# A change to a kernel

A Trainium2 kernel in raw Bass. Each change is traced through the code before it is run; then its result is given, and at the end why.

## The inputs

From the reference program:

~~~python
D_MODEL = 1024
BATCH = 1
SEQ = 1024
DEPTH = 1
DEC_BATCH = 8
DEC_SEQ = 4
PAST_LEN = 8192
PAGE_SIZE = 128
N_META = 16
N_BRANCH = 4
N_HEADS = 4
BRANCH_W = D_MODEL // N_BRANCH
HEAD_V = BRANCH_W // N_HEADS
HGRN_DK = HEAD_V
RWKV_N = HEAD_V
GLA_DK = HEAD_V // 2
MLSTM_DK = HEAD_V // 2
RWKV_W_LORA = D_MODEL // 16
RWKV_A_LORA = D_MODEL // 16
RWKV_G_LORA = D_MODEL // 8
RWKV_LN_EPS = 64e-5
GLA_GATE_RANK = 16
GLA_GATE_TAU = 16.0
CONV_W = 4
D_FF = 4 * D_MODEL
CHUNK = 64
EPS = 1e-6
HG_SIZES = (N_HEADS * HGRN_DK, N_HEADS * HGRN_DK, BRANCH_W, BRANCH_W)
RW_SIZES = (BRANCH_W, BRANCH_W, BRANCH_W, RWKV_W_LORA, RWKV_A_LORA, RWKV_G_LORA)
GL_SIZES = (N_HEADS * GLA_DK, N_HEADS * GLA_DK, BRANCH_W, GLA_GATE_RANK, BRANCH_W)
ML_SIZES = (2 * N_HEADS * MLSTM_DK, BRANCH_W, N_HEADS, N_HEADS, BRANCH_W)
RW_W = sum(RW_SIZES)
IN_SIZES = (sum(HG_SIZES), RW_W, sum(GL_SIZES), sum(ML_SIZES), N_BRANCH * D_MODEL)
IN_COLS = sum(IN_SIZES)
~~~

The reference program's inputs, by name, type and shape:

~~~text
x_prompt: float32 [1, 1024, 1024]
x_sample: float32 [8, 4, 1024]
state_hgrn: float32 [1, 8, 4, 64, 64]
state_rwkv: float32 [1, 8, 4, 64, 64]
state_rwkv_shift: float32 [1, 8, 1024]
state_gla: float32 [1, 8, 4, 32, 64]
state_mlstm_c: float32 [1, 8, 4, 32, 64]
state_mlstm_n: float32 [1, 8, 4, 32]
state_mlstm_m: float32 [1, 8, 4]
state_mlstm_conv: float32 [1, 8, 3, 256]
meta_tokens: float32 [16, 1024]
norm_mix: float32 [1, 1024]
norm_mlp: float32 [1, 1024]
norm_final: float32 [1024]
w_in: float32 [1, 1024, 7704]
hgrn_lb: float32 [1, 256]
hgrn_norm: float32 [1, 256]
rwkv_mu: float32 [1, 1024]
rwkv_w0: float32 [1, 256]
rwkv_w_up: float32 [1, 64, 256]
rwkv_a0: float32 [1, 256]
rwkv_a_up: float32 [1, 64, 256]
rwkv_g_up: float32 [1, 128, 256]
rwkv_k_k: float32 [1, 256]
rwkv_k_a: float32 [1, 256]
rwkv_r_k: float32 [1, 256]
rwkv_ln_w: float32 [1, 256]
rwkv_ln_b: float32 [1, 256]
gla_gate_up: float32 [1, 16, 128]
gla_gate_b: float32 [1, 128]
gla_norm: float32 [1, 256]
mlstm_conv_w: float32 [1, 4, 256]
mlstm_conv_b: float32 [1, 256]
mlstm_i_b: float32 [1, 4]
mlstm_f_b: float32 [1, 4]
mlstm_norm: float32 [1, 256]
w_branch: float32 [1, 4, 256, 1024]
w_out: float32 [1, 1024, 1024]
w_up: float32 [1, 1024, 4096]
w_down: float32 [1, 4096, 1024]
~~~

## The kernel

This version passes the check below. Parts that the changes do not touch are left out, as marked.

~~~python
import numpy as np
import concourse.bass as bass
from concourse import mybir
from contextlib import ExitStack
F32 = mybir.dt.float32
U8 = mybir.dt.uint8
ALU = mybir.AluOpType
ACT = mybir.ActivationFunctionType
AX = mybir.AxisListType
D, META, SEQ, NSEQ, DSEQ, FF = 1024, 16, 1024, 8, 4, 4096
P = 128
NP = META + SEQ
NT = NP + NSEQ * DSEQ
GRP = 358
W = 3 * GRP
TILES = NT // P
LASTW = NT - TILES * P
TAIL = NP - TILES * P
SEGS = 1 + NSEQ
KD = D // P
EPS, LN_EPS = 1e-6, 64e-5
DECAY = float(np.exp(-0.5))
HALVES = [1, 2, 4, 8, 16, 32, 64]
LHALVES = [1, 2, 4, 8]
BIG = 1e30
DEPTH = 1
O_HG, O_RW, O_GL, O_ML, O_GATE = 0, 1024, 2048, 2832, 3608
ML_T = [O_ML, O_ML + 128, O_ML + 520, O_ML + 648]
ML_V = [O_ML + 256, O_ML + 384]
GL_T = [O_HG, O_HG + 128, O_HG + 256, O_HG + 384, O_HG + 768, O_HG + 896,
        O_GL, O_GL + 128, O_GL + 528, O_GL + 656]
GL_V = [O_HG + 512, O_HG + 640, O_GL + 256, O_GL + 384]
RW_T = [O_RW + 128 * j for j in range(8)]
SMALL = [(O_GL + 512, 16, 0), (O_ML + 512, 4, 32), (O_ML + 516, 4, 64)]
COLS = {}
# ... lines 36 to 40 left out
NCOLS = sum(n for _, n in COLS.values())
def constants():
# ... lines 43 to 45 left out
    def pair(h):
        return ((s // (2 * h)) == (t // (2 * h))) & (s % (2 * h) < h) & (t % (2 * h) >= h)
    lv = [pair(h) for h in HALVES]
    ll = [pair(h) & same for h in LHALVES]
    f = {
        "eps": np.tile(np.array([[EPS, LN_EPS]]), (P, 1)),
# ... lines 52 to 56 left out
        "keep": np.tile((np.where(np.arange(W) < NP, np.arange(W) % P,
                                  (np.arange(W) - NP) % DSEQ) != 0)[None], (P, 1)),
        "ind_t": np.tile((np.arange(SEGS)[:, None] == seg[None, :LASTW])[None], (P, 1, 1)),
# ... lines 60 to 72 left out
SEMAPHORES = """
    act_step banks_free0 banks_free1 chunk_done0 chunk_done1 chunk_loaded0 chunk_loaded1 consts
    conv_ready dn_ready down0 down1 down_used0 down_used1 dve_step gl_att gl_ds gl_dsu gl_e
    gl_f gl_go gl_kh gl_kt gl_ln gl_o gl_on gl_ot gl_qk gl_qx gl_s gl_sq gl_vx gl_x
    gl_z gl_zz ht_ready mix_ready ml_att ml_bc ml_conv
    ml_copied ml_ds ml_dsu ml_e ml_gbd ml_go ml_if ml_kh ml_kt ml_ln ml_mt ml_o ml_on
    ml_ot ml_pre ml_qx ml_rows ml_s ml_sc ml_silu ml_sq ml_vx ml_x out phase
    rstd ml_ms ml_rs gl_ms gl_rs rw_ms rw_rs select_turn weights_hi hn_ready split0 split1 parts act_sq act_spilled0 act_spilled1 act_back zeroed states_final states_in gl_third gl_dk gl_qe gt_free gt_done gt_sent z0 z1 pz sig mul0 mul1 mix_add rw_copied rw_ds rw_dsu rw_ex rw_ex_used rw_go rw_hs rw_kkr rw_kt rw_kv rw_lev
    rw_lor rw_lora rw_m rw_m1 rw_mix rw_n rw_on rw_ot rw_pre rw_qx rw_r rw_rhs rw_s rw_sq rw_t rw_u
    rw_us rw_vx rw_w rw_wlx rw_y rw_yc shift_ready small sq_ready spilled sq_used wb0 wb1 wb_used0
    wb_used1 wga ws x0 x1 x2 x3 res_back act_hi act_parts act_used xr xr_ready y_out y_ready
""".split()
GL_ATT = [0, 2, 4, 1, 3, 6, 5, 7]
class Steps:
    def __init__(self, eng, sem):
        self.eng, self.sem, self.n, self.i = eng, sem, 0, None
    def did(self, ins):
        ins.then_inc(self.sem, 1)
        self.n += 1
    def settle(self):
        if self.i is None:
            self.eng.wait_ge(self.sem, self.n)
        else:
            self.eng.wait_ge(self.sem, self.i * self.per + self.n)
    def enter(self, i, per):
        self.i, self.per, self.start = i, per, self.n
    def leave(self, times):
        assert self.n - self.start == self.per, (self.n - self.start, self.per)
        self.n, self.i = self.start + self.per * times, None
def build(nc, A, OUT, fcols, ucols, fdim, udim):
    ctx = ExitStack()
    with ctx:
        def sb(name, cols, dt=F32):
            return ctx.enter_context(nc.sbuf_tensor(name, [P, cols], dt))
        def sb_twice(name, cols):
            with nc.sbuf_tensor(name + "_parts", [P, cols], mybir.dt.float32r) as parts:
                pass
            return sb(name, cols), parts
        sems = {name: ctx.enter_context(nc.semaphore(name)) for name in SEMAPHORES}
        def S(name):
            return sems[name]
        (HT, HT_R), (OT, OT_R) = ([x[:, :].rearrange("p (k t) -> p k t", k=KD) for x in sb_twice(name, KD * W)]
                                  for name in ("HT", "OT"))
        CF, CF_R = sb_twice("CF", fdim)
        CU = sb("CU", udim, U8)
        CC = sb("CC", NCOLS)
        WGA = sb("WGA", P)
        RING, RING_R = (x[:, :].rearrange("p (u k c) -> p u k c", u=2, k=8) for x in sb_twice("RING", 2 * 8 * P))
        PSt = ctx.enter_context(nc.psum_tensor("PS", [P, 8 * 512], F32))
        def PS(b, lo=0, hi=512):
            return PSt[:, b * 512 + lo:b * 512 + hi]
        NA = (nc.sbuf_usable_end - nc.sbuf_base) // 4 - 16
        with nc.sbuf_tensor("MIX_parts", [P, KD * W], mybir.dt.float32r) as MIX_R:
            with nc.sbuf_tensor("between", [P, KD * W], F32):
                with nc.sbuf_tensor("HN_parts", [P, KD * W], mybir.dt.float32r) as HNH_R:
                    with nc.sbuf_tensor("ACT_parts", [P, 3 * W], mybir.dt.float32r) as ACT_R:
                        pass
        AR = sb("AR", NA)
        MIX_R, HNH_R = (x[:, :].rearrange("p (k t) -> p k t", k=KD) for x in (MIX_R, HNH_R))
        def const(name, rows=P):
            o, n = fcols[name]
            return CF[0:rows, o:o + n]
        def mask8(name, k, rows=P):
            o, n = ucols[name]
            w = {"lv": P, "lvt": P, "ll": LASTW, "llt": LASTW}[name]
            return CU[0:rows, o + k * w:o + (k + 1) * w]
        def col(name, j=0, rows=P, lo=0):
            o, _ = COLS[name]
            return CC[lo:rows, o + j:o + j + 1]
        ZS = CF[:, fcols["bd_ml"][0]:fcols["bd_ml"][0] + W]
        class Arena:
            def __init__(self, at=0):
                self.at = at
            def take(self, pattern=None, rows=P, **dims):
                n = 1
                for v in dims.values():
                    n *= v
                o = self.at
                self.at += n
                assert self.at <= NA, (self.at, NA)
                x = AR[0:rows, o:o + n]
                if len(dims) > 1:
                    names = " ".join(dims)
                    x = x.rearrange(f"p ({names}) -> p {names}", **dims)
                return x
        EPS_COL = {EPS: slice(0, 1), LN_EPS: slice(1, 2)}
        ident, ones, keep = const("ident"), const("ones"), const("keep")
        bd2 = const("bd_gl")[:, 0:P]
        def cols3(b):
            return PSt[:, b * 512:(b + 3) * 512].rearrange("p (g c) -> p g c", g=3)[:, :, 0:GRP]
        def half(x, h, second):
            names = " ".join("abc"[:len(x.shape) - 2])
            y = x.rearrange(f"p {names} (n t) -> p {names} n t", t=2 * h)
            return y[(slice(None),) * (len(y.shape) - 1) + (slice(h, 2 * h) if second else slice(0, h),)]
        def row3(x):
            return x.rearrange("p (g c) -> p g c", g=3)
        def bc(x, shape):
            return x.to_broadcast(shape)
        a = Arena()
        GA = a.take(c=W)
        KEEPTO = a.at
        a = Arena(KEEPTO)
        XT = a.take(k=KD, t=W)
        SQB = a.take(u=2, t=W)
        RST = a.take(t=W)
        WS = a.take(k=KD, c=68)
        CUF = a.take(c=udim)
        a = Arena(KEEPTO)
        RI, RF, RT, RB, RM, RNG, RG, RSC, RKH = (a.take(rows=4, c=W) for _ in range(9))
        a.at = max(a.at, 0)
        WS_END = KEEPTO + KD * W + 3 * W + KD * 68
        RM0 = a.take(rows=4, c=20)
        FP = a.take(g=2, c=NP + 3 + NSEQ * (DSEQ + 3))
        M4 = a.take(s=4, t=W)
        VA = a.take(t=TILES + 1, h=4, c=65)
        SM = a.take(s=SEGS, c=260)
        EMM = a.take(t=TILES + 1, h=4)
        MC = a.take(s=4, t=P)
        GBD = a.take(rows=4, h=4, t=P)
        GST = a.take(rows=4, t=P)
        MX = a.take(h=4, t=P)
        MQH = a.take(h=4, t=P)
        MATT = a.take(h=4, t=P)
        MKH = a.take(c=P)
        MON = a.take(h=4, c=64)
        MSQ = a.take(h=4, c=64)
        MTMP = a.take(c=260)
        MS = a.take(k=8, h=4)
        MQX = a.take(s=SEGS, t=LASTW)
        MVX = a.take(s=SEGS, c=260)
        MES = a.take(s=SEGS)
        MSL = a.take(n=TILES)
        a = Arena(KEEPTO)
        GQ = a.take(g=3, t=W)
        GK = a.take(g=3, t=W)
        GB0 = a.at
        GB = a.take(g=3, t=W)
        GV = a.take(t=TILES + 1, c=512)
        GX0 = a.at
        GX = a.take(g=3, l=10, t=P)
        GE0 = a.at
        GE = a.take(g=3, l=2, t=P)
        a.at = max(a.at, GE0 + 3 * W)
        GATT = a.take(h=8, t=P)
        GKH = a.take(c=3 * P)
        b = Arena(0)
        GSQ = b.take(h=8, c=64)
        GON = b.take(h=8, c=64)
        GTMP = a.take(c=512)
        GMS = a.take(k=2, h=8)
        SG = a.take(s=SEGS, c=512)
        GES = a.take(g=3, s=SEGS)
        b = Arena(GX0)
        GT = b.take(g=3, t=W)
        GTMPL = Arena(GB0).take(s=SEGS, c=256)
        GXL = Arena(GX0).take(g=3, l=7, t=LASTW)
        b = Arena(GX0 + 3 * 7 * LASTW)
        GVX = b.take(s=SEGS, c=256)
        assert b.at <= GE0
        b = Arena(GE0)
        GL_ = b.take(g=3, t=W)
        b = Arena(GE0)
        GEL = b.take(g=3, l=2, t=LASTW)
        GQX = b.take(g=3, s=SEGS, t=LASTW)
        a = Arena()
        R10 = a.take(s=10, t=W)
        RBV = a.take(g=2, t=W)
        RTMP0 = a.at
        RA = a.take(g=2, t=W)
        RWL = a.take(g=2, t=W)
        RKK = a.take(g=2, t=W)
        RE = a.take(g=2, t=W)
        RX = a.take(g=2, t=W)
        RKP = a.take(g=2, t=W)
        RCS = a.take(g=2, t=TILES)
        REC = a.take(g=2, t=TILES)
        REC2 = a.take(g=2, t=TILES)
        RES = a.take(g=2, s=SEGS)
        SHI = a.take(s=8, q=NSEQ)
        SHO = a.take(s=8, q=SEGS)
        OMK = a.take(g=2)
        RWK = a.take(w=256)
        RGU = a.take(w=256)
        RSTATE = a.take(s=SEGS, c=256)
        RXC = a.take(c=256)
        assert a.at <= NA
        b = Arena(RTMP0)
        RD = b.take(s=8, t=W)
        b = Arena(RTMP0)
        RC = b.take(s=10, t=P)
        RD0 = b.at
        RPB = b.take(h=4, k=2, t=P)
        RPK = b.take(h=4, k=2, t=P)
        RTT = b.take(h=4, t=P)
        RTI = b.take(h=4, t=P)
        RM10 = b.at
        RM1 = b.take(h=4, t=P)
        RKB = b.take(c=512)
        RV = b.take(c=256)
        RRS = b.take(c=256)
        RUS = b.take(c=256)
        RY = b.take(h=4, c=64)
        RMS_ = b.take(k=4, h=4)
        RTM = Arena(b.at).take(c=256)
        RSQ = Arena(RM10).take(h=4, c=64)
        RQX = b.take(k=2, g=2, s=SEGS, t=LASTW)
        RVX = b.take(s=SEGS, c=256)
        RUX = b.take(s=SEGS, c=256)
        RDSL = Arena(RD0).take(s=SEGS, c=P)
        assert b.at <= RTMP0 + 12 * W, b.at - RTMP0 - 12 * W
        a = Arena(0)
        MIX = a.take(k=KD, t=W)
        XR = a.take(k=KD, t=W)
        HNH0 = a.at
        WB = a.take(u=2, k=8, c=P)
        GZ = a.take(u=2, t=W)
        GPR = a.take(u=3, t=W)
# ... lines 290 to 294 left out
        WHI_R = CF_R[:, fcols["bd_gl"][0]:fcols["bd_gl"][0] + 2 * KD * P].rearrange("p (u k c) -> p u k c", u=2, k=KD)
        ACTA = Arena(0).take(k=2 * KD, t=W)
        ACTB = Arena(HNH0).take(k=KD, t=W)
        STG = SQ2
        w0 = fcols["bd_gl"][0] + 2 * KD * P
        AHI_R = [ACT_R[:, 0:W], ACT_R[:, W:2 * W]]
        ALO_R = [ACT_R[:, 2 * W:3 * W], CF_R[:, w0:w0 + W]]
        def act_row(r):
            return ACTA[:, r] if r < 16 else HT[:, r - 16] if r < 24 else ACTB[:, r - 24]
# ... lines 304 to 307 left out
        def barrier(e, k):
            e.drain().then_inc(S("phase"), 1)
            e.wait_ge(S("phase"), 4 * k)
        def pe_chunk(e, u, bank):
            for g in range(3):
                for k in range(KD):
                    last = e.matmul(PS(bank + g, 0, GRP), RING[:, u, k, :], HT[:, k, g * GRP:(g + 1) * GRP],
                                    start=k == 0, stop=k == KD - 1)
            return last
        def pe_pair(e, p, ev):
            for u in range(2):
                e.wait_ge(S(f"chunk_loaded{u}"), (p + 1) * 16)
                e.wait_ge(S(f"banks_free{u}"), ev + 1)
                pe_chunk(e, u, 3 * u).then_inc(S(f"chunk_done{u}"), 1)
        def gate_work(e, n, first_pair, first_tile):
            for u in range(2):
                for g in range(3):
                    c = 3 * u + g
                    if g == 0:
                        e.wait_ge(S(f"chunk_loaded{u}"), (n + first_pair + 1) * 16)
                    e.wait_ge(S("gt_free"), (n + first_tile) * 6 + (c + 1))
                    for k in range(KD):
                        last = e.matmul(PS(6 + c % 2, 0, GRP), RING[:, u, k, :], HT[:, k, g * GRP:(g + 1) * GRP],
                                        start=k == 0, stop=k == KD - 1)
                        if k % 2 and k < KD - 1:
                            yield
                    last.then_inc(S("gt_done"), 1)
                    if g == 2:
                        e.drain().then_inc(S(f"chunk_done{u}"), 1)
                    yield
        def gate_out(e, n, c, first_tile):
            u, g = c // 3, c % 3
            if g == 0:
                e.wait_ge(S("gt_sent"), ((n + first_tile) * 2 + (u + 1)) * 16)
            e.wait_ge(S("gt_done"), (n + first_tile) * 6 + (c + 1))
            e.activation(ZS[:, g * GRP:(g + 1) * GRP], PS(6 + c % 2, 0, GRP), ACT.Copy).then_inc(S("gt_free"), 1)
            if g == 2:
                e.wait_ge(S("gt_free"), (n + first_tile) * 6 + (c + 3))
                e.dma_start(A["gates"][bass.ds(n * 2 + (2 * first_tile + u), 1)].rearrange("o p t -> (o p) t"),
                            ZS).then_inc(S("gt_sent"), 16)
        def steps(work, k):
            for _ in range(k):
                next(work, None)
        def pe_vpair(e, p, ev):
            for u in range(2):
                e.wait_ge(S(f"chunk_loaded{u}"), (p + 1) * 16)
                e.wait_ge(S(f"banks_free{u}"), ev + 1)
                for t in range(TILES + 1):
                    w = P if t < TILES else LASTW
                    o = 3 * u * 512 + t * P
                    for k in range(KD):
                        last = e.matmul(PSt[0:w, o:o + P], HT[:, k, t * P:t * P + w], RING[:, u, k, :],
                                        start=k == 0, stop=k == KD - 1)
                last.then_inc(S(f"chunk_done{u}"), 1)
        def evac(e, u, p, emit, copy_in=None):
            e.wait_ge(S(f"chunk_done{u}"), p + 1)
            emit(3 * u).then_inc(S(f"banks_free{u}"), 1)
        def act_copy(e, out, in_, func=ACT.Copy, **kw):
            return e.activation(out, in_, func, **kw)
        def evac_v(e, u, p, dst, eng_act):
            def emit(b):
                src = PSt[:, b * 512:b * 512 + TILES * P].rearrange("p (t c) -> p t c", t=TILES)
                tail = PSt[0:LASTW, b * 512 + TILES * P:b * 512 + (TILES + 1) * P]
                for t in range(2):
                    o, i = (dst(0), src) if t == 0 else (dst(1), tail)
                    if len(o.shape) - len(i.shape) == 1:
                        i = i.rearrange("p (h c) -> p h c", c=64) if t else i.rearrange("p t (h c) -> p t h c", c=64)
                    if eng_act:
                        last = e.activation(o, i, ACT.Copy)
                    else:
                        last = e.tensor_copy(o, i)
                return last
            evac(e, u, p, emit)
        def rms_pe(e, r, bank=0):
            for k in range(KD):
                e.wait_ge(S("sq_ready"), r * KD + k + 1)
                for g in range(3):
                    last = e.matmul(PS(bank + g, 0, GRP), ones, rms_sq[r][:, k % 2, g * GRP:(g + 1) * GRP],
                                    start=k == 0, stop=k == KD - 1)
                last.then_inc(S("sq_used"), 1)
        def rms_act(e, st, r, rst, src, ready=None, bank=0):
            for k in range(KD):
                if ready is not None:
                    ready(k)
                if k >= 2:
                    e.wait_ge(S("sq_used"), r * KD + k - 1)
                e.activation(rms_sq[r][:, k % 2, :], src[:, k, :], ACT.Square,
                             scale=D ** -0.5).then_inc(S("sq_ready"), 1)
            e.wait_ge(S("sq_used"), (r + 1) * KD)
            rstd(e, st, row3(rst), cols3(bank)).then_inc(S("rstd"), 1)
        def rstd(e, st, out, in_, eps=EPS):
            st.did(e.activation(out, in_, ACT.Ln, bias=const("eps", in_.shape[0])[:, EPS_COL[eps]]))
            st.settle()
            return e.activation(out, out, ACT.Exp, scale=-0.5)
        def exp_ln_table(e):
            e.preload_act_table_set("natural_log_exp_and_others")
        def rms_dve(e, r, rst, src, dst, name, each=None):
            e.wait_ge(S("rstd"), r + 1)
            for k in range(KD):
                ins = e.scalar_tensor_tensor(dst[:, k, :], src[:, k, :], col(name, k), rst, ALU.mult, ALU.mult)
                if each is not None:
                    each(ins)
            return ins
        rms_sq = [SQB, SQ2, SQ3]
        def split_hi(e, hi, x):
            return e.tensor_copy(hi, x)
        def split_lo(e, lo, hi, x):
            return e.tensor_tensor(lo, x, hi.bitcast(F32), ALU.subtract)
        def split_chunk(e, u, p):
            e.wait_ge(S(f"chunk_loaded{u}"), (p + 1) * 16)
            split_hi(e, WHI_R[:, u], RING[:, u]).then_inc(S("weights_hi"), 1)
            e.wait_ge(S("weights_hi"), p * 2 - (2 * P_OUT - u - 1))
            split_lo(e, RING_R[:, u], WHI_R[:, u], RING[:, u]).then_inc(S(f"split{u}"), 1)
        def pe_split_pair(e, p, ev, xhi, xlo, before_second=None):
# ... lines 422 to 434 left out
        P_OUT, P_UP, P_DOWN = 30, 34, 50
        EV_RW = 10
        EV_OUT, EV_UP = 14, 18
# ... lines 438 to 445 left out
            def load(u, p):
                e.dma_start(RING[:, u], A["w_all"][bass.ds(p * 2 + u, 1)].rearrange(
                    "o p k c -> (o p) k c")).then_inc(S(f"chunk_loaded{u}"), 16)
# ... lines 449 to 458 left out
        def pool_program(e):
# ... lines 460 to 464 left out
            e.memset(RM0, 0.0)
            e.memset(FP[:, :, 0:3], 0.0).then_inc(S("zeroed"), 1)
            e.wait_ge(S("zeroed"), 1)
            fdec = FP[:, :, NP + 3:].rearrange("p g (q c) -> p g q c", q=NSEQ)
            for g in range(2):
                e.dma_start(fdec[:, g, :, 0:3], A["conv"][:, g]).then_inc(S("states_in"), 16)
            for h in range(4):
                r = slice(32 * h, 32 * h + 32)
                e.dma_start(SM[r, 1:, h * 65:h * 65 + 64], A["mc"][:, h].rearrange("s k v -> k s v")).then_inc(S("states_in"), 16)
                e.dma_start(SM[r, 1:, h * 65 + 64], A["mn"][:, h].rearrange("s k -> k s")).then_inc(S("states_in"), 16)
            e.dma_start(RM0[:, 12:20], A["mm"].rearrange("s h -> h s")).then_inc(S("states_in"), 16)
            e.wait_ge(S("states_in"), 11 * 16)
            e.wait_ge(S("conv_ready"), 2)
            for g in range(2):
                e.dma_start(OUT["conv_p"][:, g], FP[:, g, NP:NP + 3]).then_inc(S("out"), 16)
                e.dma_start(OUT["conv_s"][:, g], fdec[:, g, :, DSEQ:DSEQ + 3]).then_inc(S("out"), 16)
            e.wait_ge(S("states_final"), 1)
            for h in range(4):
                r = slice(32 * h, 32 * h + 32)
# ... lines 484 to 490 left out
            e.memset(SG, 0.0)
            e.memset(GATT, 0.0).then_inc(S("zeroed"), 1)
            e.wait_ge(S("zeroed"), 2)
            def gl_states(out):
                for h in range(4):
                    r = slice(64 * (h % 2), 64 * (h % 2) + 64)
                    c = (h // 2) * P + (h % 2) * 64
                    q = slice(32 * h, 32 * h + 32)
                    if out:
                        e.dma_start(OUT["hg"][:, h].rearrange("s k v -> k s v"), SG[r, :, c:c + 64]).then_inc(S("out"), 16)
                        e.dma_start(OUT["gl"][:, h].rearrange("s k v -> k s v"), SG[q, :, 256 + 64 * h:320 + 64 * h]).then_inc(S("out"), 16)
                    else:
                        e.dma_start(SG[r, 1:, c:c + 64], A["hg"][:, h].rearrange("s k v -> k s v")).then_inc(S("states_in"), 16)
                        e.dma_start(SG[q, 1:, 256 + 64 * h:320 + 64 * h], A["gl"][:, h].rearrange("s k v -> k s v")).then_inc(S("states_in"), 16)
            gl_states(False)
            e.wait_ge(S("states_final"), 2)
            gl_states(True)
            e.wait_ge(S("out"), 22 * 16)
            barrier(e, 3)
            e.memset(RSTATE, 0.0).then_inc(S("zeroed"), 1)
            e.wait_ge(S("zeroed"), 3)
            e.dma_start(SHI, A["shift"]).then_inc(S("rw_w"), 16)
            e.dma_start(RWK, A["rw_wa"]).then_inc(S("rw_w"), 16)
            e.dma_start(RGU, A["rw_g"]).then_inc(S("rw_w"), 16)
            def rw_states(out):
                for h in range(4):
                    r = slice(64 * (h % 2), 64 * (h % 2) + 64)
                    c = (h // 2) * P + (h % 2) * 64
                    if out:
                        e.dma_start(OUT["rw"][:, h].rearrange("s k v -> k s v"), RSTATE[r, :, c:c + 64]).then_inc(S("out"), 16)
                    else:
                        e.dma_start(RSTATE[r, 1:, c:c + 64], A["rw"][:, h].rearrange("s k v -> k s v")).then_inc(S("states_in"), 16)
            rw_states(False)
            e.wait_ge(S("shift_ready"), 1)
            e.dma_start(OUT["shift"], SHO).then_inc(S("out"), 16)
            e.wait_ge(S("states_final"), 3)
            rw_states(True)
            e.wait_ge(S("out"), 27 * 16)
            barrier(e, 4)
            def wb(j, u):
                e.dma_start(WB[:, u], A["w_br"][bass.ds(j, 1)].rearrange("o p k c -> (o p) k c")).then_inc(S(f"wb{u}"), 16)
            def zrow(r, u):
                e.dma_start(GZ[:, u], A["gates"][bass.ds(r, 1)].rearrange("o p t -> (o p) t")).then_inc(S(f"z{u}"), 16)
            e.wait_ge(S("gt_sent"), (1 + 4 * KD) * 16)
            for u in range(2):
                wb(u, u)
# ... lines 537 to 553 left out
            with e.Fori(0, 4) as i:
                for u in range(2):
                    e.wait_ge(S("act_sq"), i * 2 + (u + 1))
                    e.dma_start(A["acts"][bass.ds(i * 2 + u, 1)].rearrange("o p t -> (o p) t"),
                                STG[:, u]).then_inc(S(f"act_spilled{u}"), 16)
# ... lines 559 to 561 left out
            for k in range(KD):
                e.dma_start(ACTB[:, k, :], A["acts"][k]).then_inc(S("act_back"), 16)
            for k in range(KD):
                e.dma_start(HN2[:, k, :], A["x2"][k]).then_inc(S("res_back"), 16)
        @block.gpsimd
        def _(e):
            with nc.allow_non_contiguous_dma(reason="normalisers and stabilisers: a few hundred values"):
                pool_program(e)
        @block.tensor
        def _(e):
# ... lines 572 to 655 left out
            def gl_tile(n, w, last_tile):
                x, q = (GXL, GEL) if last_tile else (GX, GE)
                halves = LHALVES if last_tile else HALVES
                nl = len(halves) + 1
                v = GV[0:w, TILES] if last_tile else GV[0:w, bass.ds(n, 1)].rearrange("p o c -> p (o c)")
                att = GATT.rearrange("p h t -> p (h t)")[0:w, 0:8 * w]
                gate = gate_work(e, n, P_G1, 0) if not last_tile else iter(())
                steps(gate, 8)
                for l in range(1, nl + 1):
                    if l < nl:
                        e.wait_ge(S("gl_qk"), n * 7 + l)
                    else:
                        e.wait_ge(S("gl_dk"), n + 1)
                    if l >= 3:
                        e.wait_ge(S("gl_att"), n * 8 + l - 2)
                    for a_ in (6, 0, 1, 2, 3, 4, 5, 7):
                        h = GL_ATT[a_]
                        if h < 4:
                            r, g = slice(64 * (h % 2), 64 * (h % 2) + 64), h // 2
                        else:
                            r, g = slice(32 * (h - 4), 32 * (h - 4) + 32), 2
                        m = w if l == nl else w // 2
                        o = (3 * (l % 2) + a_ // 3) * 512 + (a_ % 3) * m
                        if a_ == 7:
                            e.wait_ge(S("gl_third"), n * 8 + l)
                        if l < nl:
                            last = e.matmul(PSt[0:w, o:o + m], x[r, g, l, 0:w], half(x[r, g, l, 0:w], halves[l - 1], True),
                                            start=True, stop=True)
                        else:
                            last = e.matmul(PSt[0:w, o:o + m], x[r, g, nl + 1, 0:w], q[r, g, 1, 0:w], start=True, stop=True)
                        if a_ == 6:
                            last.then_inc(S("gl_third"), 1)
                    last.then_inc(S("gl_s"), 1)
                    steps(gate, 1)
                steps(gate, 1)
                e.wait_ge(S("gl_att"), n * 8 + nl)
                e.wait_ge(S("gl_qe"), n + 1)
                for g in range(3):
                    last = e.transpose(PS(2, g * P, g * P + P)[0:w], x[:, g, nl, 0:w], ident)
                last.then_inc(S("gl_kt"), 1)
                if last_tile:
                    e.wait_ge(S("gl_qx"), 1)
                for h in range(8):
                    ao = GL_ATT.index(h) * w
                    e.matmul(PS(3, h * 64, h * 64 + 64)[0:w], att[:, ao:ao + w], v[:, h * 64:h * 64 + 64],
                             start=h == 0, stop=False, skip_group_check=True)
                for g in range(3):
                    lo, hi = (g * P, g * P + P) if g < 2 else (256, 512)
                    ns = SEGS if last_tile else 1
                    for s in range(ns):
# ... lines 706 to 748 left out
            for kind in range(3):
                for g in range(2):
                    if c >= 2:
                        e.wait_ge(S("rw_lev"), c - 1)
                    for tg in range(3):
                        rows = [slice(0, 64), slice(64, 128), slice(0, 128)][kind]
# ... lines 755 to 759 left out
            for kind in range(2):
                for g in range(2):
                    e.wait_ge(S("rw_lev"), c - 1)
                    e.wait_ge(S("rw_hs"), 2 * kind + g + 1)
                    for tg in range(3):
                        last = e.matmul(PS(3 * (c % 2) + tg, 0, GRP), bd2, RX[:, g, tg * GRP:(tg + 1) * GRP],
                                        start=True, stop=True)
                    last.then_inc(S("rw_lor"), 1)
                    c += 1
            e.wait_ge(S("rw_go"), 1)
            def rw_tile(n, w, last_tile):
                levels = LHALVES if last_tile else HALVES
                gate = gate_work(e, n, P_G2, TILES) if not last_tile else iter(())
                e.wait_ge(S("rw_copied"), n + 1)
                for h in range(4):
                    r, g = slice(64 * (h % 2), 64 * (h % 2) + 64), h // 2
# ... lines 776 to 929 left out
            e.sem_inc(S("gt_free"), 2)
            e.sem_inc(S("gt_sent"), 16)
# ... lines 932 to 934 left out
            def pre_conv(g):
                def emit(b):
                    lo = 2 * GRP
                    e.activation(FP[:, g, 3:3 + lo].rearrange("p (g c) -> p g c", g=2), cols3(b)[:, 0:2], ACT.Copy)
                    e.activation(FP[:, g, 3 + lo:3 + NP], PS(b + 2, 0, NP - lo), ACT.Copy)
                    return e.activation(fdec[:, g, :, 3:3 + DSEQ],
                                        PS(b + 2, NP - lo, NT - lo).rearrange("p (q c) -> p q c", q=NSEQ), ACT.Copy)
                return emit
# ... lines 943 to 1026 left out
                def tile_of(y):
                    return y[:, :, TILES * P:NT] if last_tile else y[:, :, bass.ds(n * P, P)]
# ... lines 1029 to 1033 left out
                e.activation(q[:, :, 1, :], tile_of(GQ), ACT.Copy).then_inc(S("gl_dk"), 1)
# ... lines 1035 to 1148 left out
        def _(e):
# ... lines 1150 to 1157 left out
            e.sem_inc(S("mul0"), 1)
            e.sem_inc(S("mul1"), 1)
# ... lines 1160 to 1171 left out
            def dec(x, k=None):
                x = x[:, NP:NT].rearrange("p (q c) -> p q c", q=NSEQ)
                return x if k is None else x[:, :, k]
# ... lines 1175 to 1185 left out
            def parts(x):
                return (x[:, 0:TILES * P].rearrange("p (n t) -> p n t", t=P),
                        x[:, TILES * P:NP].rearrange("p (n t) -> p n t", n=1),
                        x[:, NP:NT].rearrange("p (n t) -> p n t", t=DSEQ))
# ... lines 1190 to 1226 left out
            def ml_tile(n, w, last_tile):
                def tile_of(x):
                    return x[:, TILES * P:NT] if last_tile else x[:, bass.ds(n * P, P)]
# ... lines 1230 to 1267 left out
                st.settle()
                e.tensor_tensor(m[5], m[4], m[2], ALU.mult).then_inc(S("ml_ms"), 1)
                e.wait_ge(S("ml_rs"), n + 1)
                st.did(e.tensor_tensor(m[7], m[6], m[2], ALU.mult))
                st.settle()
                e.tensor_tensor(MON[0:w], o[:, :, 0:64], bc(m[7].unsqueeze(2), [w, 4, 64]), ALU.mult).then_inc(S("ml_on"), 1)
                bdm = const("bd_ml")
                if last_tile:
# ... lines 1276 to 1286 left out
                    st.settle()
                    e.tensor_tensor(SM, SM, MVX, ALU.add).then_inc(S("states_final"), 1)
                else:
                    e.wait_ge(S("ml_ds"), n + 1)
# ... lines 1291 to 1322 left out
            st.settle()
            e.wait_ge(S("zeroed"), 2)
            e.wait_ge(S("states_in"), (11 + 8) * 16)
            e.sem_inc(S("gl_go"), 1)
            def gl_tile(n, w, last_tile):
# ... lines 1328 to 1330 left out
                def tile_of(y):
                    i = (slice(None),) * (len(y.shape) - 1)
                    return y[i + (slice(TILES * P, NT),)] if last_tile else y[i + (bass.ds(n * P, P),)]
# ... lines 1334 to 1347 left out
                else:
                    ins = e.tensor_tensor(x[:, :, nl, :], bc(b[:, :, P - 1:P], b.shape), b, ALU.subtract)
                ins.then_inc(S("gl_x"), 1)
                qt, kt = tile_of(GQ), tile_of(GK)
                e.wait_ge(S("gl_e"), 2 * n + 1)
                for l, h in enumerate(halves):
                    for y, second in ((kt, False), (qt, True)):
                        o = half(x[:, :, l + 1, :], h, second)
                        ins = e.tensor_tensor(o, o, half(y, h, second), ALU.mult)
                    ins.then_inc(S("gl_qk"), 1)
                e.wait_ge(S("gl_e"), 2 * n + 2)
                st.did(e.tensor_tensor(q[:, :, 0, :], x[:, :, 0, :], qt, ALU.mult))
                if last_tile:
                    st.settle()
                    e.tensor_copy(GES[:, :, 0], x[:, :, 0, TAIL - 1])
                    st.did(e.tensor_copy(GES[:, :, 1:], x[:, :, 0, TAIL:w].rearrange("p g (q c) -> p g q c", c=DSEQ)[:, :, :, DSEQ - 1]))
# ... lines 1364 to 1366 left out
                    ins.then_inc(S("gl_qx"), 1)
                e.tensor_tensor(x[:, :, nl, :], x[:, :, nl, :], kt, ALU.mult).then_inc(S("gl_qe"), 1)
                att = GATT.rearrange("p h t -> p (h t)")[0:w, 0:8 * w].rearrange("p (h t) -> p h t", h=8)
                if last_tile:
                    st.did(e.memset(att, 0.0))
                    st.settle()
                for l in range(1, nl + 1):
                    if l >= 2:
                        e.wait_ge(S("gl_att"), n * 8 + l - 1)
                    e.wait_ge(S("gl_s"), n * 8 + l)
                    ps = PSt[0:w, 3 * (l % 2) * 512:3 * (l % 2 + 1) * 512].rearrange("p (b c) -> p b c", b=3)
                    m = mask8("ll" if last_tile else "lv", l - 1, w)
                    e.sem_inc(S("select_turn"), 1)
                    for j in range(3):
                        k = 3 if j < 2 else 2
                        dst = att[:, 3 * j:3 * j + k]
                        if l < nl:
                            h = halves[l - 1]
                            dst, mk = half(dst, h, True), half(m, h, True)
                            src = ps[:, j, 0:k * w // 2].rearrange("p (a n t) -> p a n t", a=k, t=h)
                        else:
                            mk, src = m, ps[:, j, 0:k * w].rearrange("p (a t) -> p a t", a=k)
                        ins = e.copy_predicated(dst, bc(mk.unsqueeze(1), dst.shape), src)
                    ins.then_inc(S("gl_att"), 1)
                e.wait_ge(S("gl_kh"), n + 1) if last_tile else None
                bdm = const("bd_gl")
                if not last_tile:
                    e.wait_ge(S("gl_ds"), n + 1)
                    st.did(e.tensor_tensor(GTMP, PS(4), bdm, ALU.mult))
# ... lines 1396 to 1400 left out
                e.wait_ge(S("gl_sq"), n + 1)
                e.tensor_reduce(GMS[0:w, 0], GSQ[0:w], AX.X, ALU.add).then_inc(S("gl_ms"), 1)
                e.wait_ge(S("gl_rs"), n + 1)
                o = PS(3).rearrange("p (h c) -> p h c", h=8)[0:w]
                e.tensor_tensor(GON[0:w], o, bc(GMS[0:w, 1].unsqueeze(2), [w, 8, 64]), ALU.mult).then_inc(S("gl_on"), 1)
                if last_tile:
                    for g in range(3):
# ... lines 1408 to 1430 left out
                        else:
                            ins.then_inc(S("states_final"), 1)
                e.wait_ge(S("gl_ot"), n + 1)
                for j in range(4):
# ... lines 1435 to 1465 left out
            for g in range(2):
                ins = e.tensor_scalar(RKK[:, g], z[:, 2 + g], col("rwkv_k_k", g), None, ALU.mult)
            ins.then_inc(S("rw_kkr"), 1)
            st.did(e.tensor_scalar(OMK, CC[:, COLS["rwkv_k_a"][0]:COLS["rwkv_k_a"][0] + 2], -1.0, 1.0, ALU.mult, ALU.add))
            e.wait_ge(S("rw_lev"), 6)
            st.settle()
            for g in range(2):
                st.did(e.tensor_scalar(RKP[:, g], RA[:, g], col("rwkv_k_a", g), OMK[:, g:g + 1], ALU.mult, ALU.add))
            st.settle()
            st.did(e.tensor_tensor(RKP, RKP, z[:, 2:4], ALU.mult))
            e.wait_ge(S("rw_lev"), 8)
            st.did(e.tensor_scalar(RE, RE, 1e-12, None, ALU.max))
            st.settle()
# ... lines 1479 to 1482 left out
            for g in range(2):
                e.scalar_tensor_tensor(RX[:, g], z[:, g], col("rwkv_r_k", g), RKP[:, g], ALU.mult, ALU.mult).then_inc(S("rw_hs"), 1)
            for g in range(2):
                e.wait_ge(S("rw_lor"), 9 + g)
# ... lines 1487 to 1506 left out
            e.tensor_tensor(R10[:, 2:4], z[:, 0:2], RE, ALU.mult).then_inc(S("rw_ex_used"), 1)
# ... lines 1508 to 1511 left out
            e.tensor_tensor(R10[:, 6:8], RA, RE, ALU.mult).then_inc(S("rw_ex_used"), 1)
# ... lines 1513 to 1517 left out
            e.sem_inc(S("rw_go"), 1)
# ... lines 1519 to 1521 left out
                def tile_of(y):
                    return y[:, TILES * P:NT] if last_tile else y[:, bass.ds(n * P, P)]
                def v4(x, k=4):
                    return x[0:w].rearrange("p (h t) -> p h t", h=k)
# ... lines 1526 to 1540 left out
                e.sem_inc(S("select_turn"), 1)
# ... lines 1542 to 1568 left out
                        e.sem_inc(S("select_turn"), 1)
# ... lines 1570 to 1593 left out
                            e.sem_inc(S("rw_dsu"), 1)
# ... lines 1595 to 1613 left out
                e.tensor_reduce(r[2], RSQ[0:w], AX.X, ALU.add).then_inc(S("rw_ms"), 1)
# ... lines 1615 to 1647 left out
                        e.tensor_tensor(mix, mix, GPR[:, br - 1], ALU.add).then_inc(S("mix_add"), 1)
# ... lines 1649 to 1655 left out
            def residual(i, u):
                e.wait_ge(S(f"chunk_done{u}"), i + P_OUT + 1)
                xr = row3(XR[:, bass.ds(i * 2 + u, 1), :].rearrange("p o t -> p (o t)"))
                e.tensor_tensor(xr, cols3(3 * u), xr, ALU.add).then_inc(S("xr_ready"), 1)
                e.wait_ge(S("xr_ready"), i * 2 + (u + 1))
                e.sem_inc(S(f"banks_free{u}"), 1)
# ... lines 1662 to 1667 left out
                    e.tensor_scalar(hn, x, CC[:, bass.ds(k + c0, 1)], None, ALU.mult).then_inc(S("parts"), 1)
# ... lines 1669 to 1674 left out
            def relu(i, u, dst):
                e.wait_ge(S(f"chunk_done{u}"), i + (P_UP + 1))
                e.scalar_tensor_tensor(row3(dst), cols3(3 * u), 0.0, row3(RST2), ALU.max, ALU.mult).then_inc(S(f"banks_free{u}"), 1)
            def relu_rows(lo, n, base):
                with e.Fori(0, n) as i:
                    for u in range(2):
                        relu(i + lo, u, base[:, bass.ds(i * 2 + u, 1), :].rearrange("p o t -> p (o t)"))
                        split_chunk(e, u, i + (P_UP + lo + 1))
# ... lines 1683 to 1699 left out
            def add_residual(k, n, v):
                e.wait_ge(S(f"down{v}"), n + 1)
                x = HN2[:, bass.ds(k, 1), :].rearrange("p o t -> p (o t)")
                e.tensor_tensor(row3(x), cols3(3 * v), row3(x), ALU.add).then_inc(S("dn_ready"), 1)
                e.wait_ge(S("dn_ready"), k + 1)
                e.sem_inc(S(f"down_used{v}"), 1)
            def down_parts(jj, first, last):
                for r in range(FF // P):
                    e.wait_ge(S("act_hi"), jj * 32 + (r + 1))
                    if r == 24:
                        e.wait_ge(S("act_back"), 8 * 16)
                    split_lo(e, ALO_R[r % 2], AHI_R[r % 2], act_row(r)).then_inc(S("act_parts"), 1)
                    if r == 0 and not first:
                        for v in range(2):
                            add_residual(jj * 2 + (v - 2), jj - 1, v)
                    if r % 4 == 3 and not (r < 7 and first) and not (r == 31 and last):
                        q = r // 4 + 1
                        split_chunk(e, q % 2, jj * 4 + (P_DOWN + q // 2))
# ... lines 1718 to 1725 left out
def kernel(**inputs):
    import concourse.bacc as bacc
    from concourse.bass_utils import run_bass_kernel_spmd
    I = {k: np.asarray(v) for k, v in inputs.items()}
    assert I["hgrn_lb"].shape[0] == DEPTH == 1
    f32 = np.float32
    def chunk(w, c):
        return w[:, c:c + P].reshape(KD, P, P).transpose(1, 0, 2)
# ... lines 1734 to 1755 left out
    def pack(parts):
        at, where = 0, {}
        for k, v in parts.items():
            where[k] = (at, v.shape[1])
            at += v.shape[1]
        return np.concatenate(list(parts.values()), 1), where
# ... lines 1762 to 1783 left out
    for name, a in arrays.items():
        a = np.ascontiguousarray(a)
        feeds[f"in_{name}"] = a
        A[name] = nc.dram_tensor(f"in_{name}", a.shape, mybir.dt.from_np(a.dtype), kind="ExternalInput").ap()
    for name, shape in outs.items():
        OUT[name] = nc.dram_tensor(f"out_{name}", shape, F32, kind="ExternalOutput").ap()
    A["acts"] = nc.dram_tensor("acts", (KD, P, W), F32, kind="Internal").ap()
    A["gates"] = nc.dram_tensor("gates", (32, P, W), F32, kind="Internal").ap()
    A["x2"] = nc.dram_tensor("residual", (KD, P, W), F32, kind="Internal").ap()
    build(nc, A, OUT, fcols, ucols, cfa.shape[1], cua.shape[1])
    R = run_bass_kernel_spmd(nc, [feeds], core_ids=[0]).results[0]
# ... lines 1795 to 1800 left out
    def both(a):
        return a[None, 0:1], a[None, 1:]
# ... lines 1803 to 1808 left out
~~~

## The check

Each version is built for the chip and then run in the instruction-level simulator with its race detector on. The run must end, and the outputs must be finite and agree with the reference within bounds. A version can fail by a data race, a semaphore race, a deadlock, NaN or inf, wrong values, a read of memory that it has not written, or a refusal by the build. The simulator fills memory that was never written with NaN and refuses most reads of bytes that still belong to an earlier tile.

## Change 1, to the kernel above

~~~diff
--- before.py
+++ after.py
@@ -77,12 +77,12 @@
     gl_z gl_zz ht_ready mix_ready ml_att ml_bc ml_conv
     ml_copied ml_ds ml_dsu ml_e ml_gbd ml_go ml_if ml_kh ml_kt ml_ln ml_mt ml_o ml_on
     ml_ot ml_pre ml_qx ml_rows ml_s ml_sc ml_silu ml_sq ml_vx ml_x out phase
-    rstd ml_ms ml_rs gl_ms gl_rs rw_ms rw_rs select_turn weights_hi hn_ready split0 split1 parts act_sq act_spilled0 act_spilled1 act_back zeroed states_final states_in gl_third gl_dk gl_qe gt_free gt_done gt_sent z0 z1 pz sig mul0 mul1 mix_add rw_copied rw_ds rw_dsu rw_ex rw_ex_used rw_go rw_hs rw_kkr rw_kt rw_kv rw_lev
+    rstd ml_ms ml_rs gl_ms gl_rs rw_ms rw_rs select_turn weights_hi hn_ready split0 split1 parts act_sq act_spilled0 act_spilled1 act_back zeroed states_final states_in gl_qb gl_third gl_dk gl_qe gt_free gt_done gt_sent z0 z1 pz sig mul0 mul1 mix_add rw_copied rw_ds rw_dsu rw_ex rw_ex_used rw_go rw_hs rw_kkr rw_kt rw_kv rw_lev
     rw_lor rw_lora rw_m rw_m1 rw_mix rw_n rw_on rw_ot rw_pre rw_qx rw_r rw_rhs rw_s rw_sq rw_t rw_u
     rw_us rw_vx rw_w rw_wlx rw_y rw_yc shift_ready small sq_ready spilled sq_used wb0 wb1 wb_used0
     wb_used1 wga ws x0 x1 x2 x3 res_back act_hi act_parts act_used xr xr_ready y_out y_ready
 """.split()
-GL_ATT = [0, 2, 4, 1, 3, 6, 5, 7]
+GL_DIAG = {0: (0, 0), 2: (0, 1), 4: (0, 2), 1: (1, 0), 3: (1, 1), 6: (1, 2), 5: (2, 0), 7: (2, 1)}
 class Steps:
     def __init__(self, eng, sem):
         self.eng, self.sem, self.n, self.i = eng, sem, 0, None
@@ -212,6 +212,8 @@
         GX = a.take(g=3, l=10, t=P)
         GE0 = a.at
         GE = a.take(g=3, l=2, t=P)
+        GQC = a.take(l=7, g=3, t=P // 2)
+        GQB = a.take(b=2, c=8 * (P // 2))
         a.at = max(a.at, GE0 + 3 * W)
         GATT = a.take(h=8, t=P)
         GKH = a.take(c=3 * P)
@@ -233,7 +235,7 @@
         GL_ = b.take(g=3, t=W)
         b = Arena(GE0)
         GEL = b.take(g=3, l=2, t=LASTW)
-        GQX = b.take(g=3, s=SEGS, t=LASTW)
+        GQX = Arena(GX0 + 3 * 7 * LASTW).take(g=3, s=SEGS, t=LASTW)
         a = Arena()
         R10 = a.take(s=10, t=W)
         RBV = a.take(g=2, t=W)
@@ -503,6 +505,23 @@
                         e.dma_start(SG[r, 1:, c:c + 64], A["hg"][:, h].rearrange("s k v -> k s v")).then_inc(S("states_in"), 16)
                         e.dma_start(SG[q, 1:, 256 + 64 * h:320 + 64 * h], A["gl"][:, h].rearrange("s k v -> k s v")).then_inc(S("states_in"), 16)
             gl_states(False)
+            def gl_by_head(n, w, halves):
+                m = w // 2
+                heads2, heads4 = const("bd_gl")[:, 0:P:64], const("bd_gl")[:, 2 * P:4 * P:64]
+                for l in range(1, len(halves) + 1):
+                    e.wait_ge(S("gl_qk"), n * 7 + l)
+                    if l > 2:
+                        e.wait_ge(S("gl_s"), n * 8 + (l - 2))
+                    qc, qb = GQC[:, l - 1, :, 0:m], GQB[:, l % 2]
+                    o = qb[:, 0:4 * m].rearrange("p (g h t) -> p g h t", g=2, h=2)
+                    for g in range(2):
+                        e.tensor_tensor(o[:, g], bc(qc[:, g:g + 1], [P, 2, m]), bc(heads2.unsqueeze(2), [P, 2, m]), ALU.mult)
+                    o = qb[:, 4 * m:8 * m].rearrange("p (h t) -> p h t", h=4)
+                    e.tensor_tensor(o, bc(qc[:, 2:3], [P, 4, m]), bc(heads4.unsqueeze(2), [P, 4, m]),
+                                    ALU.mult).then_inc(S("gl_qb"), 1)
+            with e.Fori(0, TILES) as n:
+                gl_by_head(n, P, HALVES)
+            gl_by_head(TILES, LASTW, LHALVES)
             e.wait_ge(S("states_final"), 2)
             gl_states(True)
             e.wait_ge(S("out"), 22 * 16)
@@ -663,28 +682,24 @@
                 steps(gate, 8)
                 for l in range(1, nl + 1):
                     if l < nl:
-                        e.wait_ge(S("gl_qk"), n * 7 + l)
+                        e.wait_ge(S("gl_qb"), n * 7 + l)
+                        m = w // 2
+                        for g in range(3):
+                            lo, hi = ((0, 2), (2, 4), (4, 8))[g]
+                            last = e.matmul(PS(3 * (l % 2), lo * m, hi * m)[0:w], x[:, g, l, 0:w],
+                                            GQB[:, l % 2, lo * m:hi * m], start=True, stop=True)
                     else:
                         e.wait_ge(S("gl_dk"), n + 1)
-                    if l >= 3:
-                        e.wait_ge(S("gl_att"), n * 8 + l - 2)
-                    for a_ in (6, 0, 1, 2, 3, 4, 5, 7):
-                        h = GL_ATT[a_]
-                        if h < 4:
-                            r, g = slice(64 * (h % 2), 64 * (h % 2) + 64), h // 2
-                        else:
-                            r, g = slice(32 * (h - 4), 32 * (h - 4) + 32), 2
-                        m = w if l == nl else w // 2
-                        o = (3 * (l % 2) + a_ // 3) * 512 + (a_ % 3) * m
-                        if a_ == 7:
-                            e.wait_ge(S("gl_third"), n * 8 + l)
-                        if l < nl:
-                            last = e.matmul(PSt[0:w, o:o + m], x[r, g, l, 0:w], half(x[r, g, l, 0:w], halves[l - 1], True),
-                                            start=True, stop=True)
-                        else:
-                            last = e.matmul(PSt[0:w, o:o + m], x[r, g, nl + 1, 0:w], q[r, g, 1, 0:w], start=True, stop=True)
-                        if a_ == 6:
-                            last.then_inc(S("gl_third"), 1)
+                        for h in (5, 0, 2, 4, 1, 3, 6, 7):
+                            r, g = ((slice(64 * (h % 2), 64 * (h % 2) + 64), h // 2) if h < 4
+                                    else (slice(32 * (h - 4), 32 * (h - 4) + 32), 2))
+                            if h == 7:
+                                e.wait_ge(S("gl_third"), n + 1)
+                            b, c = GL_DIAG[h]
+                            last = e.matmul(PS(3 * (l % 2) + b, c * w, c * w + w)[0:w], x[r, g, nl + 1, 0:w],
+                                            q[r, g, 1, 0:w], start=True, stop=True)
+                            if h == 5:
+                                last.then_inc(S("gl_third"), 1)
                     last.then_inc(S("gl_s"), 1)
                     steps(gate, 1)
                 steps(gate, 1)
@@ -696,7 +711,7 @@
                 if last_tile:
                     e.wait_ge(S("gl_qx"), 1)
                 for h in range(8):
-                    ao = GL_ATT.index(h) * w
+                    ao = h * w
                     e.matmul(PS(3, h * 64, h * 64 + 64)[0:w], att[:, ao:ao + w], v[:, h * 64:h * 64 + 64],
                              start=h == 0, stop=False, skip_group_check=True)
                 for g in range(3):
@@ -1351,10 +1366,10 @@
                 qt, kt = tile_of(GQ), tile_of(GK)
                 e.wait_ge(S("gl_e"), 2 * n + 1)
                 for l, h in enumerate(halves):
-                    for y, second in ((kt, False), (qt, True)):
-                        o = half(x[:, :, l + 1, :], h, second)
-                        ins = e.tensor_tensor(o, o, half(y, h, second), ALU.mult)
-                    ins.then_inc(S("gl_qk"), 1)
+                    o = half(x[:, :, l + 1, :], h, False)
+                    e.tensor_tensor(o, o, half(kt, h, False), ALU.mult)
+                    o = GQC[:, l, :, 0:w // 2].rearrange("p g (n t) -> p g n t", t=h)
+                    e.tensor_tensor(o, half(x[:, :, l + 1, :], h, True), half(qt, h, True), ALU.mult).then_inc(S("gl_qk"), 1)
                 e.wait_ge(S("gl_e"), 2 * n + 2)
                 st.did(e.tensor_tensor(q[:, :, 0, :], x[:, :, 0, :], qt, ALU.mult))
                 if last_tile:
@@ -1374,19 +1389,20 @@
                     if l >= 2:
                         e.wait_ge(S("gl_att"), n * 8 + l - 1)
                     e.wait_ge(S("gl_s"), n * 8 + l)
-                    ps = PSt[0:w, 3 * (l % 2) * 512:3 * (l % 2 + 1) * 512].rearrange("p (b c) -> p b c", b=3)
                     m = mask8("ll" if last_tile else "lv", l - 1, w)
                     e.sem_inc(S("select_turn"), 1)
-                    for j in range(3):
-                        k = 3 if j < 2 else 2
-                        dst = att[:, 3 * j:3 * j + k]
-                        if l < nl:
-                            h = halves[l - 1]
-                            dst, mk = half(dst, h, True), half(m, h, True)
-                            src = ps[:, j, 0:k * w // 2].rearrange("p (a n t) -> p a n t", a=k, t=h)
-                        else:
-                            mk, src = m, ps[:, j, 0:k * w].rearrange("p (a t) -> p a t", a=k)
-                        ins = e.copy_predicated(dst, bc(mk.unsqueeze(1), dst.shape), src)
+                    if l < nl:
+                        h = halves[l - 1]
+                        dst = half(att, h, True)
+                        ins = e.copy_predicated(dst, bc(half(m, h, True).unsqueeze(1), dst.shape),
+                                                PS(3 * (l % 2), 0, 4 * w)[0:w].rearrange("p (a n t) -> p a n t", a=8, t=h))
+                    else:
+                        for heads in (slice(0, 5, 2), slice(1, 4, 2), slice(6, 7), slice(5, 8, 2)):
+                            b, c = GL_DIAG[heads.start]
+                            dst = att[:, heads]
+                            k = dst.shape[1]
+                            ins = e.copy_predicated(dst, bc(m.unsqueeze(1), dst.shape), PS(
+                                3 * (l % 2) + b, c * w, (c + k) * w)[0:w].rearrange("p (a t) -> p a t", a=k))
                     ins.then_inc(S("gl_att"), 1)
                 e.wait_ge(S("gl_kh"), n + 1) if last_tile else None
                 bdm = const("bd_gl")
~~~

### Trace

1. Hunks in diff order.
- Semaphores: `gl_qb` is added. `GL_ATT` is replaced by `GL_DIAG`, which maps head to (bank, column).
- Arena: `GQC` (7·3·64 = 1344 words) and `GQB` (2·512 = 1024) follow `GE`. `GQX` moves from behind `GEL` to `GX0 + 3*7*LASTW`.
- Pool: new `gl_by_head` waits on `gl_qk` and `gl_s`, writes `GQB` and increments `gl_qb`.
- PE levels: each level issues three matmuls from `GQB`, waiting on `gl_qb`. The last level issues eight by-head matmuls. The `gl_att` wait inside the level loop is gone, and `gl_third` now counts once per tile.
- PE output: `ao = h * w`.
- DVE products: the q half goes to `GQC`.
- DVE select: one `copy_predicated` per level from one bank, and four at the last level.

2. Sizes. NP = 1040, NT = 1072, TILES = 8, LASTW = 48, W = 1074. From GE0: 768 + 1344 + 1024 = 3136 words, below 3W = 3222, so `a.at = max(...)` gives the same total as before and `GATT` does not move. `GL_` shares these bytes, but it belongs to the preparation before the tiles. Its producers and last readers are left out.

3. Do the Pool operands hold? `qc[:, g:g+1]` is [P,1,m], broadcast to [P,2,m]. `heads2` takes columns 0 and 64 of the first block diagonal, and `heads4` takes columns 256, 320, 384 and 448. These suit 64-row and 32-row heads, since the state layout uses `c:c + 64` and `256 + 64 * h` with the same rows. Everything is in SBUF, as GPSIMD needs. The constant's own lines are left out.

4. Is one matmul per group legal and correct? m = 64 puts output columns 0:128, 128:256 and 256:512 in bank 3·(l%2). That is exactly 512 fp32, one bank. For w = 48, m = 24 and 8m = 192. Each matmul starts and stops on its own columns, so cleared bits harm no open sum. Stationary columns in the second half of each pair hold the unmultiplied factor, and the mask `pair(h)` admits only s in the first half. The DVE source of 4w = 8m columns, viewed as (a=8, n, t=h), matches the layout h·m. For h = 8 and w = 48, n is 3. The values agree.

5. Last level. `GL_DIAG` puts heads 0,2,4 in bank b=0, heads 1,3,6 in b=1 and heads 5,7 in b=2. DVE slices (0,5,2), (1,4,2), (6,7) and (5,8,2) start at columns c = 0, 0, 2, 0 with k = 3, 2, 1, 2, which matches. Heads 5 and 7 use rows 32-63 and 96-127 in one bank. The Trainium skill's PSUM page says two TensorE writes from different row tiles of one tiling mode into one bank × quadrant collide. `if h == 7: e.wait_ge(S("gl_third"), n + 1)` waits for head 5's completion, one increment per tile. Bank b=0 has rows starting at 0 for all three. Bank b=1 has rows 64-127, 64-127 and 64-95, all overlapping. That place closes.

6. Can `GQB` be overwritten early? At l = 3 Pool waits `gl_s` ≥ 8n+1, the end of the level 1 matmuls on slot 1. At l = 7 it waits 8n+5. For the next tile, l = 1 waits for `gl_qk` ≥ 7(n+1)+1. DVE gives that only after its select loop has waited for `gl_s` of 8n+8, so slots 1 and 0 are both free. `GQC` is rewritten then too, after Pool's reads, because `gl_s` 8n+7 needs `gl_qb` 7n+7. The last tile waits from 56+1 and 64+1, which fits 8 earlier trips.

7. Is there a cycle? DVE issues all `gl_qk` increments before its select loop, waiting only on ACT for `gl_e`. Pool needs `gl_qk` and an earlier `gl_s`. PE needs `gl_qb`. For trip 0, counts 1 to 7 advance with no circle among the printed lines.

8. What now keeps PE from refilling a score bank before DVE has read it? Level 1 writes bank 3 and level 3 writes bank 3 again. The old order came from `if l >= 3: e.wait_ge(S("gl_att"), n * 8 + l - 2)`, so at n = 0, l = 3 PE waited for `gl_att` ≥ 1. The new branch has only `e.wait_ge(S("gl_qb"), n * 7 + l)`, here 3. Could that imply the DVE read? `gl_qb` = 3 follows `gl_qk` ≥ 3 and `gl_s` ≥ 1. `gl_s` ≥ 1 is PE's own completion of level 1. `gl_qk` 3 comes from DVE's product loop.

9. DVE order at n = 0: the seven `gl_qk` increments, then `gl_e` ≥ 2, the `q[:, :, 0, :]` product, the `gl_qe` product, and only then the select loop. The first reads `PS(3, 0, 512)` after `gl_s` ≥ 1 and gives `gl_att` 1. DVE issues the `gl_qk` 3 increment before that read, so it says nothing about the read's end.

10. Neighbours on PE: `steps(gate, 1)` yields `gate_work` matmuls, whose waits are `gt_free` and `chunk_loaded`. These come from ACT and DMA, not from the select loop. So level 3's write of bank 3 and DVE's level 1 read of bank 3 have no ordering. Level 2 against level 4 in bank 0 is alike. In a middle trip (n = 4, l = 5) PE waits `gl_qb` ≥ 33, reached through `gl_qk` ≥ 33 and `gl_s` ≥ 35, again with no `gl_att`. At l = 8 only `gl_dk` ≥ n+1, an ACT copy, guards banks 0-2, while DVE's level 6 read of bank 0 may be pending. In the last tile l = 3 and 4 have the same gap, and so does l = 5.

11. The wait `e.wait_ge(S("gl_att"), n * 8 + nl)` comes after the level loop and is too late. Pool may run up to level 7 while DVE has not begun its selects, so level 1 scores may also be lost in bank 3. The first thing met is an unordered write and read of the same bank, on every schedule, since no chain exists.

12. `GQX` and `GVX` now both start at GX0+1008 (1296 and 2304 words). Whether PE's reads of `GQX` end before `GVX` is written rests on lines left out, so this stays open. It falls in the last tile, later than step 10.

13. Forecast: Pool's new path and the layouts hold, but removing the `gl_att` wait leaves TensorE's level l write unordered with VectorE's level l−2 read of the same PSUM bank. It should first be reported in tile 0 at level 3. Wrong values would follow from the same cause, but the race is certain on any schedule and ranks first.

Verdict before the run: it fails with a data race (chance of passing: 4 in 100).

### Result

The version failed with a data race.

~~~text
PsumBankConflict: PSUM bank conflict (core 0): PE WRITE(PS) and the earlier DVE READ(PS) both use PSUM bank 3, partitions 0-31, and nothing orders them: the earlier instruction is DVE instruction #281 and engine PE is only synchronized with DVE instructions through #270.
Prior Instruction I-4649 : DVE CopyPredicated out=[dt.float32@AR_set+22411:[[29262, 128], [2, 512]]] in=[dt.uint8@CU_set+1:[[2352, 128], [0, 8], [2, 64]], dt.float32@PS_set+1536:[[4096, 128], [1, 512]]]  update:S[gl_att]++1
Current Instruction I-1308 :  PE Matmult wait:S[gl_qb]>=R[PE_tmp_1305] out=[dt.float32@PS_set+1536:[[4096, 128], [1, 128]]] in=[dt.float32@AR_set+21812:[[29262, 128], [1, 128]], dt.float32@AR_set+15732:[[29262, 128], [1, 128]]] start_tensor_calc=True stop_tensor_calc=True tile_size=(128, 128) tile_position=(0, 0) 
~~~

## Trying a fix

Step 8 found it: the PE `Matmult` waiting on `gl_qb` can write bank 3 while the DVE `CopyPredicated` that raises `gl_att` still reads it. PE knows DVE only through #270, not #281. Restoring the deleted `gl_att` wait before both branches also guards `gl_dk`'s last level.

~~~diff
--- before.py
+++ after.py
@@ -682,4 +682,6 @@
                 steps(gate, 8)
                 for l in range(1, nl + 1):
+                    if l >= 3:
+                        e.wait_ge(S("gl_att"), n * 8 + l - 2)
                     if l < nl:
                         e.wait_ge(S("gl_qb"), n * 7 + l)
~~~

Each write from level 3 on now follows the select that read its bank two levels earlier, in full and last tiles. `gl_att` counts 8 per full tile, so the wait values fit. No circle appears: select l−2 needs only `gl_s` of l−2 and work already queued. Remaining risk is the shared start of `GQX` and `GVX`, whose order rests on left-out lines, and `GL_` under `GQC` and `GQB`. Passing is likely. Chance of passing: 88 in 100.

The patched version passed the check.

The run confirms that the restored wait orders the score-bank refills; the patched version was not run on a chip. The patch cures the fault. It takes back only the removal of the `gl_att` wait and keeps every other part of the change. The doubts about `GQX`, `GVX` and `GL_` rest on left-out lines.

## Why change 1 failed

The Trainium skill's PSUM page asks for an order between two engines on one bank × quadrant. Before the change, the `gl_att` wait for level l−2 gave it within a tile, and the wait for `n * 8 + nl` covered levels 1 and 2 of the next. A chip could be harmed (not run): the page reports PSUM_COLLISION with wrong read data, and level 3 could also overwrite unread scores.

The trace in hindsight. The forecast was right. Steps 8 to 10 decided it, and they hold. The recount holds: 3136 against 3222 words, `gl_qb` 33 and `gl_s` 35 at n = 4, l = 5, and both `GQX` and `GVX` at `GX0` + 1008. The overlap in step 12 is in the printed lines, but whether it is safe rests on left-out lines. The patched version has it too and passes the simulator, which settles the doubt for the checker only. Steps 2 and 3 also leaned on left-out producers and constants, likewise unchanged in the patched version.

To carry over. When a change gives a matmul loop a new producer semaphore, check that each refill of a PSUM bank is still ordered after the consumer's read: an operand-ready count issued before that read, or PE's own completion, does not order it.
